# A change to a kernel

A Trainium2 kernel in raw Bass for eight cores. Each change is traced through the code before it is run; then its result is given, and at the end why.

## The inputs

From the reference program:

~~~python
D_MODEL = 1024
BATCH = 4
SEQ = 8192
DEPTH = 4
CHUNK = 64
EXPAND = 2
D_MIX = EXPAND * D_MODEL
D_A = D_MIX // 2
D_B = D_MIX - D_A
D_C = D_MIX // 2
D_D = D_MIX - D_C
POOL_WINDOWS = (2, 4, 8, 16)
N_POOL_GROUPS = len(POOL_WINDOWS)
POOL_GROUP = D_A // N_POOL_GROUPS
SHORT_CONV = 3
SGU_BLOCK = 128
SGU_HEADS = 4
SGU_HEAD_DIM = D_C // SGU_HEADS
CONF_CONV = 31
IN_EVEN = 2 * D_A + 4 * D_B
IN_ODD = 3 * D_C + 3 * D_D
N_EVEN = (DEPTH + 1) // 2
N_ODD = DEPTH // 2
DEEPNORM_ALPHA = (2 * DEPTH) ** 0.25
DEEPNORM_BETA = (8 * DEPTH) ** -0.25
LN_EPS = 1e-5
kernel_name = "hybrid_pool_conv_sgu_conformer_deepnorm"
def setup_inputs(seed: int = 0) -> dict:
    key = jax.random.key(seed)
    ks = jax.random.split(key, 20)
    f32 = jnp.float32
    nrm = lambda k, shp, sc: (jax.random.normal(k, shp, f32) * sc).astype(f32)
    return {
        "x": nrm(ks[0], (BATCH, SEQ, D_MODEL), 1.0),
        "ln_g": 1.0 + nrm(ks[1], (DEPTH, D_MODEL), 0.02),
        "ln_b": nrm(ks[2], (DEPTH, D_MODEL), 0.02),
        "w_in_even": nrm(ks[3], (N_EVEN, D_MODEL, IN_EVEN), D_MODEL ** -0.5),
        "w_out_even": nrm(ks[4], (N_EVEN, D_MIX, D_MODEL), DEEPNORM_BETA * D_MIX ** -0.5),
        "pool_w": nrm(ks[5], (N_EVEN, N_POOL_GROUPS, POOL_GROUP, POOL_GROUP), POOL_GROUP ** -0.5),
        "pool_scale": 1.0 + nrm(ks[6], (N_EVEN, D_A), 0.1),
        "sconv_w": nrm(ks[7], (N_EVEN, SHORT_CONV, D_B), SHORT_CONV ** -0.5),
        "sconv_b": nrm(ks[8], (N_EVEN, D_B), 0.02),
        "w_in_odd": nrm(ks[9], (N_ODD, D_MODEL, IN_ODD), D_MODEL ** -0.5),
        "w_out_odd": nrm(ks[10], (N_ODD, D_MIX, D_MODEL), DEEPNORM_BETA * D_MIX ** -0.5),
        "sgu_ln_g": 1.0 + nrm(ks[11], (N_ODD, D_C), 0.02),
        "sgu_ln_b": nrm(ks[12], (N_ODD, D_C), 0.02),
        "sgu_w": nrm(ks[13], (N_ODD, SGU_HEADS, SGU_BLOCK, SGU_BLOCK), SGU_BLOCK ** -0.5),
        "sgu_b": 1.0 + nrm(ks[14], (N_ODD, SGU_HEADS, SGU_BLOCK), 0.01),
        "dconv_w": nrm(ks[15], (N_ODD, CONF_CONV, D_D), CONF_CONV ** -0.5),
        "dconv_b": nrm(ks[16], (N_ODD, D_D), 0.02),
        "dnorm_g": 1.0 + nrm(ks[17], (N_ODD, D_D), 0.02),
        "dnorm_b": nrm(ks[18], (N_ODD, D_D), 0.02),
    }
~~~

## The kernel

This version passes the check below. Parts that the changes do not touch are left out, as marked.

~~~python
import numpy as np
from contextlib import ExitStack
import concourse.bass as bass
import concourse.mybir as mybir
from concourse.bass_utils import run_bass_kernel_spmd
F32 = mybir.dt.float32
BF16 = mybir.dt.bfloat16
AF = mybir.ActivationFunctionType
ALU = mybir.AluOpType
D = 1024
NT = 4096
HIN = 144
ALPHA = float((2 * 4) ** 0.25)
EPS = 1e-5
POOL_W = (2, 4, 8, 16)
STS = [(0, 768), (768, 1664), (1664, 2560), (2560, 3328), (3328, 4096)]
HX = (144, 128, 64, 32)
HO = (128, 128, 32, 0)
HZ = (0, 128, 0, 32)
ZH = 128
NB = (NT + ZH) // 16
WX = 912
WO = 896
FG = (3, 2, 1, 0)
SEQ = [(l, s) for l in range(4) for s in range(len(STS))]
NK = len(SEQ)
# ... lines 27 to 29 left out
    def add(name, n):
        nonlocal pos
        lay[name] = pos
        pos += n
# ... lines 34 to 44 left out
COL, NCOL = col_layout()
def halves(lo, hi):
    m = (lo + hi) // 2
    return [(lo, m), (m, hi)]
def subtiles(s, e, halo):
    out = [(-halo, halo)] if (s == 0 and halo) else []
    return out + [(t, 128) for t in range(s, e, 128)]
def in_subs(l, s):
    a, b = STS[s]
    if l == 0 and s == 0:
        return [(-144, 32), (-128, 128)] + subtiles(a, b, 0)
    return subtiles(a, b, HX[l])
def hc(l, s):
    return HX[l] if s == 0 else 0
def out_subs(l, s):
    a, b = STS[s]
    if l % 2 == 0:
        return [(n, [(0, n, t, 1)]) for (t, n) in subtiles(a, b, HO[l])]
    ho = HO[l] if s == 0 else 0
    W4 = (b - a + ho) // 4
    lst = []
    for c in range(0, 4 * W4, 128):
        segs = []
        p = c
        while p < c + 128:
            f, B = p // W4, p % W4
            m = min(W4 - B, c + 128 - p)
            segs.append((p - c, m, a - ho + 4 * B + f, 4))
            p += m
        lst.append((128, segs))
    return lst
def even_dims(l, s):
    a, e = STS[s]
    n0 = e - a
    hx, ho = (HX[l], HO[l]) if s == 0 else (0, 0)
    return hx + n0, ho + n0, hx - ho, hx
def odd_dims(l, s):
    a, e = STS[s]
    n0 = e - a
    if s == 0:
        return n0 + HZ[l], n0 + HO[l], HZ[l], HO[l]
    return n0, n0, 0, 0
class Sig:
    def __init__(self, name, table, step=1):
        self.name = name
        self.step = step
        self.n = 0
        self.sem = None
        self.values = table.setdefault(name, {})
    def up(self, *key):
        self.n += self.step
        if key:
            self.values[key] = self.n
        return self.step
    def mark(self, *key):
        self.values[key] = self.n
    def at(self, *key):
        return self.values.get(key, 0)
class Eng:
    def __init__(self, e):
        self.e = e
        self.seen = {}
    def wait_ge(self, sig, value):
        if value > self.seen.get(sig.name, 0):
            self.seen[sig.name] = value
            self.e.wait_ge(sig.sem, value)
class Dry:
    def __getattr__(self, name):
        return lambda *a, **k: self
UNITS = [(k, u) for k, (l, s) in enumerate(SEQ) for u in (list(range(8)) + [11, 10, 9, 8] if l % 2 == 0 else list(range(12)))]
class Plan:
    def __init__(self):
        self.ev = []
# ... lines 118 to 123 left out
        self.pace = 1
        self.unit = 0
        self.rb = 0
        self.rslot = {}
# ... lines 128 to 130 left out
    def add(self, *e):
        self.ev.append(e)
    def tload(self, k, idx):
        self.tile_no[k, idx] = len(self.tile_no)
        self.add("Tload", k, idx)
    def give(self, item):
        if item[0] == "cast":
            n = self.ncast
            self.ncast += 1
            self.cast_no[item[1]] = n
            self.add("cast", n, item[1])
            self.made.add(item[1])
        else:
            self.add(*item)
            self.made.add(item)
    def ticks(self, lst, n):
        if lst and n:
            self.add("mark", self.ntick)
            self.ntick += 1
        for _ in range(n):
            if lst:
                self.give(lst.pop(0))
    def tick(self):
        self.ticks(self.urgent, 2)
        n = min(self.pace, self.quota)
        self.quota -= n
        self.ticks(self.bg, n)
    def need(self, names):
        while any(x not in self.made for x in names):
            self.give(self.urgent.pop(0) if self.urgent else self.bg.pop(0))
    def unit_pieces(self, l, u):
        if l % 2 == 0 and u >= 8:
            return [("wsc", l, u, 0), ("wsc", l, u, 1), ("fs", l // 2, u - 8)]
        if l == 0:
            return [("w0", u)]
        return [("wsc", l, u, pc) for pc in range(4)]
    def load_unit(self, j):
        if j >= len(UNITS):
            return
        k, u = UNITS[j]
        l, s = SEQ[k]
        if l == 0 and s == 0 and u < 8:
            self.add("Wcp", j)
            if u + 2 < 8:
# ... lines 175 to 177 left out
        else:
            self.need(self.unit_pieces(l, u))
            self.add("W", j)
    def next_unit(self):
        self.unit += 1
        return self.unit - 1
    def rload(self, k, idx):
        self.rslot[k, idx] = self.rb
        self.rb += 1
        self.add("Rload", k, idx)
    def preload(self, k):
        if k + 1 < NK:
            l, s = SEQ[k + 1]
            for idx in range(min(4, len(in_subs(l, s)))):
                self.tload(k + 1, idx)
    def fuse(self, i, g):
        self.need([("fl", i, 8), ("fl", i, 2 * g), ("fl", i, 2 * g + 1)])
        self.add("fuse", i, g)
        self.made.add(("fs", i, g))
    def lcast(self, l):
        return [("cast", ("wsc", l, u, pc)) for u in range(8 if l % 2 == 0 else 12) for pc in range(4)]
    def ga(self, l):
        return [("cast", ("wsc", l, 8 + j, hf)) for j in FG for hf in range(2)]
    def taps(self, i):
        return [("cast", ("wsc", "taps", i, q)) for q in range(8)]
    def fuse_loads(self, i):
        return [("cast", ("fl", i, 8))] + [("cast", ("fl", i, 2 * g + m2)) for g in FG for m2 in range(2)]
    def even(self, k):
        l, s = SEQ[k]
        for q in range(8):
            if k == 0 and q >= 4:
                self.fuse(0, FG[q - 4])
            if l == 0 and s == 2 and q % 2 == 1:
                self.fuse(1, FG[q // 2])
            if s == 3 and q == 1:
                self.add("oload", l // 2)
            if s == 3 and q == 4:
                self.add("oset", l // 2)
            j = self.next_unit()
# ... lines 217 to 237 left out
    def tap(self, k, q):
        self.need([("wsc", "taps", SEQ[k][0] // 2, q)])
        self.add("tap", k, q)
    def c(self, k, u, qq, j):
        self.add("c", k, u, qq, j)
        if qq == 1:
            self.load_unit(j + 3)
    def odd(self, k):
# ... lines 246 to 290 left out
        for u in range(2):
            j = self.next_unit()
            for c in range(4):
                self.add("g", k, u, c, j)
                if u == 0 and c % 2 == 1:
                    q = 6 + c // 2
                    self.add("czR", k, q - 2)
# ... lines 298 to 300 left out
                    self.add("czW", k, q)
                if u == 1 and c % 2 == 1:
                    self.add("czR", k, 6 + c // 2)
                if u == 1 and c >= 2:
                    self.add("sqr", k, c + 2)
            self.load_unit(j + 3)
            self.ticks(self.urgent, 4)
        self.preload(k)
        for u in range(4):
            j = self.next_unit()
            for qq in range(2):
# ... lines 312 to 321 left out
                else:
                    self.add("step", k, 2 * n - 4)
                    if n < 7:
                        self.add("step", k, 2 * n - 3)
        if k + 1 < NK and SEQ[k + 1][0] % 2 == 1:
            self.tap(k + 1, 0)
            self.tap(k + 1, 1)
    def t_one(self, k, idx):
        self.add("T", k, idx)
        if idx + 4 < len(in_subs(*SEQ[k])):
            self.tload(k, idx + 4)
    def out_one(self, kp, idx):
        subs = out_subs(*SEQ[kp])
        if idx + 2 < len(subs):
            self.rload(kp, idx + 2)
        self.add("o", kp, idx)
        if SEQ[kp][0] % 2 == 1:
            self.ticks(self.bg, 2)
    def build(self):
# ... lines 341 to 345 left out
        for k in range(NK + 1):
# ... lines 347 to 389 left out
            else:
                self.odd(k)
        assert not self.bg and not self.urgent
        return self
def build_program():
    plan = Plan().build()
    table = {}
    emit(Dry(), plan, table, True)
    nc = bass.Bass("TRN2", target_bir_lowering=False, dynamic_dma_scratch_size=8192)
    emit(nc, plan, table, False)
    return nc
class Region:
    def __init__(self, area, off, shape, dt):
        n = 1
        for v in shape:
            n *= v
        size = n * (2 if dt is BF16 else 4)
        self.end = off + -(-size // 256) * 256
        a = area[:, off // 2:(off + size) // 2]
        if dt is F32:
            a = a.bitcast(F32)
        if len(shape) == 2:
            a = a.rearrange("p (a b) -> p a b", a=shape[0])
        self.ap = a
def emit(nc, plan, table, dry):
    real = bass.Bass("TRN2", target_bir_lowering=False, dynamic_dma_scratch_size=8192) if dry else nc
    with ExitStack() as st:
        emit_in(real, plan, table, dry, st)
def emit_in(nc, plan, table, dry, st):
    def dram(name, shape, dt, kind):
        return nc.dram_tensor(name, list(shape), dt, kind=kind).ap()
# ... lines 421 to 439 left out
    xs_b = dram("xs_b", [128 + NT, D], F32, "Internal")
    wu_s = dram("wu_s", [4, 12, 128, 4096], BF16, "Internal")
    wt_s = dram("wt_s", [2, 8, 128, 768], BF16, "Internal")
    zd = dram("zd", [8, 128, 16, NB], BF16, "Internal")
    czd = dram("czd", [8, 128 * WO], BF16, "Internal")
    def sb(name, shape, dt):
        return st.enter_context(nc.sbuf_tensor(name, list(shape), dt))
# ... lines 447 to 460 left out
    Bias = sb("Bias", [128, 8, 128], F32)
    wbuf = sb("wbuf", [128, 3, 8, 512], BF16)
    xb16 = sb("xb16", [128, 4, D], BF16)
    xT = sb("xT", [128, 8, WX], BF16)
# ... lines 465 to 472 left out
    def reg(shape, dt, at=None):
        nonlocal pos
        r = Region(area, pos if at is None else at, shape, dt)
        if at is None:
            pos = r.end
        return r.ap
# ... lines 479 to 482 left out
    dd = [reg([WO], F32, mark + i * 3584) for i in range(3)]
    s1 = [reg([WO], BF16, mark + 10752 + i * 1792) for i in range(2)]
    zp = [reg([16, WO // 16 + 2], BF16) for _ in range(2)]
    cz = [reg([16, WO // 16], BF16) for _ in range(2)]
    th = [reg([512], BF16) for _ in range(2)]
    sgc = [reg([512], BF16) for _ in range(2)]
    t1 = reg([WO], F32)
    t2 = th
    at_sum = pos
    ssum = reg([WO], F32)
    ssq = reg([WO], F32)
    reg([WO], BF16)
    sqb = [reg([WO], BF16, at_sum + i * 1792) for i in range(5)] + [reg([WO], BF16, mark + 14336 + i * 1792) for i in range(3)]
    pos = 0
    fz = reg([8, 1024], BF16)
    fpw = reg([8, 256], BF16)
    fst = reg([8, 256], BF16)
    ez = [reg([2 + WX], BF16) for _ in range(2)]
    hsb = [reg([456], BF16) for _ in range(2)]
    sgb = [reg([456], BF16) for _ in range(2)]
    gm = [reg([WO], BF16) for _ in range(2)]
    X = [reg([16 + WX], F32) for _ in range(2)]
    SA = [reg([16 + WX], F32) for _ in range(2)]
    SB = reg([16 + WX], F32)
    acc = [reg([WO], F32) for _ in range(2)]
    sga = [reg([WO], BF16) for _ in range(2)]
    wsf = reg([512], F32, 0)
    bsg = reg([1024], F32, 2048)
    sgr = reg([512], F32, 6144)
    maskT = reg([128], F32, 8192)
    ps = st.enter_context(nc.psum_tensor("ps", [128, 8 * 512], F32))
    def bank(b):
        return ps[:, b * 512:(b + 1) * 512]
    def col(name, idx=0):
        c = COL[name] + idx
        return colp[:, c:c + 1]
    every = []
    def sig(name, step=1):
        s = Sig(name, table, step)
        if not dry:
            s.sem = st.enter_context(nc.semaphore(name))
        every.append(s)
        return s
    mm = sig("mm_done")
    ac = sig("act_done")
    dv = sig("dve_done")
    po = sig("pool_done")
    c_rep, c_colp, c_corr = (sig(n, 16) for n in ("rep_in", "colp_in", "corr_in"))
    x_in = [sig("x_in%d" % i, 16) for i in range(4)]
    r_in = [sig("r_in%d" % i, 16) for i in range(3)]
    y_out = [sig("y_out%d" % i, 16) for i in range(3)]
    w_in = [sig("w_in%d" % i, 16) for i in range(3)]
    w_f32 = [[sig("w_f32_%d%d" % (i, pc), 16) for pc in range(4)] for i in range(2)]
    w_back = [sig("w_back%d" % i, 16) for i in range(3)]
    cast = [sig("cast%d" % i, 16) for i in range(8)]
    fused = sig("fused_out", 16)
    taps_in = [sig("taps_in%d" % i, 16) for i in range(2)]
    z_out = [sig("z_out%d" % i, 16) for i in range(2)]
    z_in = [sig("z_in%d" % i, 16) for i in range(2)]
    cz_out = [sig("cz_out%d" % i, 16) for i in range(2)]
    cz_in = [sig("cz_in%d" % i, 16) for i in range(2)]
    set_in = [sig("set_in%d" % i, 16) for i in range(4)]
    lng_in, lnb_in = sig("lng_in", 16), sig("lnb_in", 16)
    x_of = [(xin, HIN), (xs_a, 128), (xs_b, 128), (xs_a, 128)]
    y_of = [(xs_a, 128), (xs_b, 128), (xs_a, 128), (out, 0)]
    tile_of = {n: key for key, n in plan.tile_no.items()}
    rows_of = {n: key for key, n in plan.rslot.items()}
    banks = table.setdefault("banks", {})
    def casted(name):
        n = plan.cast_no[name]
        return cast[n % 8], cast[n % 8].at(n)
    def stores_of(k):
        n = len(out_subs(*SEQ[k]))
        return [(y_out[plan.rslot[k, idx] % 3], ("y", k, idx)) for idx in range(n - 3, n)]
    def tile_rows(k, idx):
        l, s = SEQ[k]
        t0, n = in_subs(l, s)[idx]
        t, off = x_of[l]
        a = t[t0 + off:t0 + off + n, :]
        return a.rearrange("(i t) d -> i t d", i=32) if l % 2 else a.rearrange("(t i) d -> i t d", i=32)
    def phase_rows(k, idx, f):
        l, s = SEQ[k]
        t0, n = in_subs(l, s)[idx]
        t, off = x_of[l]
        return t[t0 + off:t0 + off + n, :].rearrange("(b f) d -> f b d", f=4)[f, :, :]
    def seg_rows(t, off, seg):
        _, m, t0, step = seg
        r = t0 + off
        if step == 1:
            return t[r:r + m, :]
        f = r % 4
        return t[r - f:r - f + 4 * m, :].rearrange("(b f) d -> f b d", f=4)[f, :, :]
    def kq_order(l):
        if l % 2 == 0:
            return list(range(8, 16)) + [6, 7, 4, 5, 2, 3, 0, 1]
        return list(range(6)) + list(range(8, 14)) + [6, 7, 14, 15]
    def tensor(e):
        pe = Eng(e)
        ring = 0
        held = set()
        owner = [None] * 8
        early = {}
        tiles = {}
        def take(by, *key):
            nonlocal ring
            while ring % 8 in held:
                ring += 1
            b = ring % 8
            ring += 1
            if owner[b]:
                pe.wait_ge(owner[b][0], owner[b][0].at(*owner[b][1]))
            owner[b] = (by, key)
            banks[key] = b
            return b
        def proj(key, by, slot, c0, cols):
            b = take(by, *key)
            for kc in range(8):
                a = cols(kc)
                n = a.free_size() if len(a.shape) == 2 else a.shape[1] * a.shape[2] * a.shape[3]
                i = e.matmul(bank(b)[:, 0:n], lhsT=wbuf[:, slot, kc, c0:c0 + 128], rhs=a, start=kc == 0, stop=kc == 7)
            i.then_inc(mm.sem, mm.up(*key))
        def flat(lo, hi):
            return lambda kc: xT[:, kc, lo:hi]
        def phased(k, fh):
            Wz, Wo, _, _ = odd_dims(*SEQ[k])
            h = Wz - Wo
            return lambda kc: xT[:, kc, h:h + Wo].rearrange("p (c f b) -> p f c b", f=4, b=32)[:, 2 * fh:2 * fh + 2, :, :]
        def unit_ready(k, j):
            l, _ = SEQ[k]
            if j < 8:
                pe.wait_ge(po, po.at("wcp", j, 3))
            else:
                pe.wait_ge(w_in[j % 3], w_in[j % 3].at("w", j))
            pe.wait_ge(dv, dv.at("T", k, len(in_subs(*SEQ[k])) - 1))
        def out_products(kp, idx, ks, first, last):
            l, _ = SEQ[kp]
            subs = out_subs(*SEQ[kp])
            n = subs[idx][0]
            c0 = sum(m[0] for m in subs[:idx])
            for h in range(2):
                b = early[kp, idx][h]
                for kq in ks:
                    if l == 0:
                        by = po if kq % 2 == 0 else ac
                        pe.wait_ge(by, by.at("wo0", kq))
                    else:
                        pe.wait_ge(*casted(("wout", l, kq)))
                    pe.wait_ge(dv, dv.at("cc", kp, kq))
                    i = e.matmul(bank(b)[0:n, 0:512], lhsT=concat[:, kq, c0:c0 + n], rhs=wout[:, kq, h * 512:(h + 1) * 512], start=kq == first, stop=kq == last)
                if ks[-1] == last:
                    i.then_inc(mm.sem, mm.up("o", kp, idx, h))
        for ev in plan.ev:
            what = ev[0]
            if what == "v":
                _, k, idx, j0, j1 = ev
                l, s = SEQ[k]
                c0 = in_subs(l, s)[idx][0] - STS[s][0] + hc(l, s)
                bs = [take(ac, "v", k, idx, gg) for gg in range(2)]
                for gg, j in enumerate((j0, j1)):
                    pe.wait_ge(w_in[j % 3], w_in[j % 3].at("w", j))
                    pe.wait_ge(dv, dv.at("T", k, idx))
                    for kc in range(8):
                        i = e.matmul(bank(bs[gg])[:, 0:512], lhsT=xT[:, kc, c0:c0 + 128], rhs=wbuf[:, j % 3, kc, :], start=kc == 0, stop=kc == 7)
                    i.then_inc(mm.sem, mm.up("v", k, idx, gg))
            elif what == "vend":
                _, k, j0, j1 = ev
                mm.mark("unit", j0)
                mm.mark("unit", j1)
            elif what == "oe":
                _, kp, idx = ev
                early[kp, idx] = [take(dv, "o", kp, idx, h) for h in range(2)]
                held.update(early[kp, idx])
                out_products(kp, idx, list(range(8)), 0, 15)
            elif what == "o":
                _, kp, idx = ev
                order = kq_order(SEQ[kp][0])
                ks = order
                if (kp, idx) in early:
                    ks = order[8:]
                else:
                    early[kp, idx] = [take(dv, "o", kp, idx, h) for h in range(2)]
                out_products(kp, idx, ks, order[0], order[15])
                held.difference_update(early[kp, idx])
            elif what == "b1":
                _, k, q, j = ev
                Wx, _, _, _ = even_dims(*SEQ[k])
                unit_ready(k, j)
                for hi_, (lo, hi) in enumerate(halves(0, Wx)):
                    proj(("h", k, q, hi_), ac, j % 3, 0, flat(lo, hi))
                    proj(("C", k, q, hi_), dv, j % 3, 128, flat(lo, hi))
            elif what == "b2":
                _, k, q, j = ev
                _, Wo, ox, _ = even_dims(*SEQ[k])
                for hi_, (lo, hi) in enumerate(halves(0, Wo)):
                    proj(("gb", k, q, hi_), ac, j % 3, 256, flat(ox + lo, ox + hi))
                    proj(("B", k, q, hi_), dv, j % 3, 384, flat(ox + lo, ox + hi))
                mm.mark("unit", j)
            elif what == "a":
                _, k, g, j = ev
                Wx, Wo, ox, _ = even_dims(*SEQ[k])
                unit_ready(k, j)
                for qq in range(2):
                    for hi_, (lo, hi) in enumerate(halves(0, Wx)):
                        proj(("xa", k, g, qq, hi_), ac, j % 3, qq * 128, flat(lo, hi))
                for qq in range(2):
                    for hi_, (lo, hi) in enumerate(halves(0, Wo)):
                        proj(("ga", k, g, qq, hi_), ac, j % 3, 256 + qq * 128, flat(ox + lo, ox + hi))
                mm.mark("unit", j)
            elif what == "fuse":
                _, i_, g = ev
                pe.wait_ge(*casted(("fl", i_, 8)))
                for k2 in range(2):
                    pe.wait_ge(*casted(("fl", i_, 2 * g + k2)))
                for kc in range(8):
                    b = take(dv if kc % 2 else ac, "fuse", i_, g, kc)
# ... lines 698 to 700 left out
            elif what == "oset":
                _, i_ = ev
                pe.wait_ge(dv, dv.at("mask", i_))
                pe.wait_ge(po, po.at("ones"))
                for n in (1, 2):
                    pe.wait_ge(set_in[n], set_in[n].at("set", i_))
                for q in range(8):
                    hd = q // 2
# ... lines 709 to 711 left out
                    i.then_inc(mm.sem, mm.up("bias", i_, q))
                pe.wait_ge(c_colp, c_colp.at("colp"))
                b = take(dv, "dbm", i_)
                for q in range(8):
                    i = e.matmul(bank(b)[:, 0:1], lhsT=onesF[:], rhs=col("db%d" % i_, q), start=q == 0, stop=q == 7)
                i.then_inc(mm.sem, mm.up("dbm", i_))
            elif what == "d":
# ... lines 719 to 725 left out
                for fh in range(2):
                    proj(("th", k, q, fh), ac, j % 3, qq * 256, phased(k, fh))
                    proj(("z", k, q, fh), dv, j % 3, qq * 256 + 128, phased(k, fh))
                mm.mark("unit", j)
            elif what == "g":
                _, k, u, c, j = ev
                unit_ready(k, j)
                for fh in range(2):
                    proj(("gd", k, u * 4 + c, fh), ac, j % 3, c * 128, phased(k, fh))
                mm.mark("unit", j)
            elif what == "c":
                _, k, u, qq, j = ev
# ... lines 738 to 747 left out
                n0 = len(in_subs(*SEQ[k])) - nch
                pe.wait_ge(ac, ac.at("v", k, n0 + nch - 1, 1))
                pe.wait_ge(dv, dv.at("mask", SEQ[k][0] // 2))
                for c in range(nch):
                    i = e.matmul(bank(bs[c // 4])[:, (c % 4) * 128:(c % 4) * 128 + 128], lhsT=vn[:, c, q * 128:(q + 1) * 128], rhs=wsT[:, u, :], start=True, stop=True)
                i.then_inc(mm.sem, mm.up("sgu", k, q))
                for fh in range(2):
                    proj(("u", k, q, fh), dv, j % 3, qq * 256 + 128, phased(k, fh))
                mm.mark("unit", j)
            elif what == "cv":
                _, k, q = ev
                _, Wo, _, _ = odd_dims(*SEQ[k])
                Bc = Wo // 16
                pe.wait_ge(z_in[q % 2], z_in[q % 2].at("z", k, q))
                if k == SEQ.index((1, 0)):
                    pe.wait_ge(po, po.at("zpad", k, q % 2))
                pe.wait_ge(dv, dv.at("exp", k, q))
                for gp in range(2):
                    b = take(ac, "cz", k, q, gp)
                    for g8 in range(8):
                        g = gp * 8 + g8
                        for d in range(3):
                            i = e.matmul(bank(b)[:, g8 * Bc:(g8 + 1) * Bc], lhsT=wc[q % 2][:, g * 3 + d, :], rhs=zp[q % 2][:, g, 2 - d:2 - d + Bc], start=d == 0, stop=d == 2)
                    i.then_inc(mm.sem, mm.up("cz", k, q, gp))
                mm.mark("cv", k, q)
            elif what == "stat":
                _, k = ev
                _, Wo, _, _ = odd_dims(*SEQ[k])
                H = Wo // 2
                for h in range(2):
                    b1 = take(ac, "mean", k, h)
                    b2 = take(dv, "var", k, h)
                    for q in range(8):
                        pe.wait_ge(cz_in[q % 2], cz_in[q % 2].at("cz", k, q))
                        i = e.matmul(bank(b1)[:, 0:H], lhsT=onesB, rhs=concat[:, 8 + q, h * H:(h + 1) * H], start=q == 0, stop=q == 7)
                    i.then_inc(mm.sem, mm.up("mean", k, h))
                    pe.wait_ge(ac, ac.at("sq", k, 7))
                    for q in range(8):
                        i = e.matmul(bank(b2)[:, 0:H], lhsT=onesB, rhs=sqb[q][:, h * H:(h + 1) * H], start=q == 0, stop=q == 7)
                    i.then_inc(mm.sem, mm.up("var", k, h))
    def scalar(e):
        act = Eng(e)
        nth = 0
        th_free = [None, None]
        act.wait_ge(c_colp, c_colp.at("colp"))
        for ev in plan.ev:
            what = ev[0]
            if what == "v":
                _, k, idx, _, _ = ev
                l, s = SEQ[k]
                vi = (in_subs(l, s)[idx][0] - STS[s][0]) // 128 + (1 if s == 0 and HX[l] == 128 else 0)
                slot = stat_slot("v", k, idx)
                act.wait_ge(po, po.at("vnm", k, idx))
                for gg in range(2):
                    act.wait_ge(mm, mm.at("v", k, idx, gg))
                    e.activation(out=vn[:, vi, gg * 512:(gg + 1) * 512], in_=bank(banks["v", k, idx, gg]), func=AF.Identity,
                                 scale=mvt[:, slot, 2:3], bias=mvt[:, slot, 3:4]).then_inc(ac.sem, ac.up("v", k, idx, gg))
            elif what == "o":
                _, kp, idx = ev
                n = out_subs(*SEQ[kp])[idx][0]
                slot = stat_slot("o", kp, idx)
                a = rbuf[0:n, plan.rslot[kp, idx] % 3, :]
                act.wait_ge(dv, dv.at("on", kp, idx))
                act.wait_ge(po, po.at("ors", kp, idx))
                e.activation(out=a, in_=a, func=AF.Copy, scale=mvt[0:n, slot, 2:3]).then_inc(ac.sem, ac.up("oa", kp, idx))
            elif what == "wo0" and ev[1] % 2:
                kq = ev[1]
                act.wait_ge(r_in[kq % 3], r_in[kq % 3].at("wo0", kq))
                act.wait_ge(po, po.at("wcp", 7, 3))
                e.activation(out=wout[:, kq, :], in_=rbuf[:, kq % 3, :], func=AF.Copy).then_inc(ac.sem, ac.up("wo0", kq))
            elif what == "b1":
                _, k, q, _ = ev
                l, s = SEQ[k]
                Wx, _, _, hx = even_dims(l, s)
                z = ez[q % 2]
                if s > 0:
                    act.wait_ge(dv, dv.at("cc", k, 8 + q - 2) if q >= 2 else dv.at("cc", k - 1, 8 + q + 6))
                    act.wait_ge(ac, ac.at("zh", k - 1, q))
                    e.activation(out=z[:, 0:2], in_=zh[:, q, :], func=AF.Copy).then_inc(ac.sem, ac.up("z0", k, q))
                for hi_, (lo, hi) in enumerate(halves(0, Wx)):
                    act.wait_ge(mm, mm.at("h", k, q, hi_))
                    if q > 0:
                        act.wait_ge(dv, dv.at("C", k, q - 1, hi_))
                    elif k > 0:
                        act.wait_ge(dv, dv.at("blockend", k - 1))
                    e.activation(out=hsb[hi_][:, 0:hi - lo], in_=bank(banks["h", k, q, hi_])[:, 0:hi - lo], func=AF.Copy).then_inc(ac.sem, ac.up("h", k, q, hi_))
                act.wait_ge(dv, dv.at("z", k, q))
                e.activation(out=zh[:, q, :], in_=z[:, Wx:Wx + 2], func=AF.Copy).then_inc(ac.sem, ac.up("zh", k, q))
            elif what == "conv3":
                _, k, q = ev
                l, s = SEQ[k]
                i_ = l // 2
                _, Wo, ox, _ = even_dims(l, s)
                act.wait_ge(dv, dv.at("z", k, q))
                if s > 0:
                    act.wait_ge(ac, ac.at("z0", k, q))
                if q >= 2:
                    act.wait_ge(dv, dv.at("cc", k, 8 + q - 2))
                e.activation(out=acc[q % 2][:, 0:Wo], in_=ez[q % 2][:, 2 + ox:2 + ox + Wo], func=AF.Identity,
                             scale=col("cw%d" % i_, 16 + q), bias=col("cb%d" % i_, q)).then_inc(ac.sem, ac.up("acc", k, q))
            elif what == "b2":
                _, k, q, _ = ev
                _, Wo, _, _ = even_dims(*SEQ[k])
                for hi_, (lo, hi) in enumerate(halves(0, Wo)):
                    act.wait_ge(mm, mm.at("gb", k, q, hi_))
                    if q > 0:
                        act.wait_ge(dv, dv.at("B", k, q - 1, hi_))
                    e.activation(out=sgb[hi_][:, 0:hi - lo], in_=bank(banks["gb", k, q, hi_])[:, 0:hi - lo], func=AF.Silu).then_inc(ac.sem, ac.up("gb", k, q, hi_))
            elif what == "a":
                _, k, g, _ = ev
                l, s = SEQ[k]
                Wx, Wo, _, hx = even_dims(l, s)
                for qq in range(2):
                    q = 2 * g + qq
                    if g < 3:
                        act.wait_ge(dv, dv.at("pl", k, 2 * (g + 1) + qq))
                    if s > 0:
                        act.wait_ge(ac, ac.at("hist", k - 1, q))
                        e.activation(out=X[qq][:, 0:16], in_=hist[:, q, :], func=AF.Copy).then_inc(ac.sem, ac.up("x0", k, q))
                    for hi_, (lo, hi) in enumerate(halves(0, Wx)):
                        act.wait_ge(mm, mm.at("xa", k, g, qq, hi_))
                        e.activation(out=X[qq][:, 16 + lo:16 + hi], in_=bank(banks["xa", k, g, qq, hi_])[:, 0:hi - lo], func=AF.Copy).then_inc(ac.sem, ac.up("xa", k, g, qq, hi_))
# ... lines 870 to 877 left out
            elif what == "fuse":
                _, i_, g = ev
                if (i_, g) != (0, 3):
                    act.wait_ge(fused, fused.at(i_, g + 1) if g < 3 else fused.at(0, 0))
                for kc in range(0, 8, 2):
                    act.wait_ge(mm, mm.at("fuse", i_, g, kc))
# ... lines 884 to 937 left out
            elif what == "fin1":
                k = ev[1]
                _, Wo, _, _ = odd_dims(*SEQ[k])
                H = Wo // 2
# ... lines 942 to 964 left out
    nstat = {}
    for ev in plan.ev:
        if ev[0] in ("v", "o"):
            nstat[ev[0:3]] = len(nstat)
    stat_at = {n: key for key, n in nstat.items()}
    def stat_slot(*key):
        return nstat[key] % 4
    def vector(e):
# ... lines 973 to 988 left out
        for ev in plan.ev:
# ... lines 990 to 992 left out
            elif what == "T":
# ... lines 994 to 996 left out
                c0 = t0 - STS[s][0] + hc(l, s)
                sl = plan.tile_no[k, idx] % 4
                dve.wait_ge(x_in[sl], x_in[sl].at("x", k, idx))
                if idx == 0 and k > 0:
                    dve.wait_ge(mm, mm.at("unit", unit_end[k - 1]))
                if k == 0 and idx == 1:
                    dve.wait_ge(dv, dv.n)
                e.transpose(out=xT[:, :, c0:c0 + n].rearrange("p k (t i) -> p t k i", i=32),
# ... lines 1005 to 1008 left out
            elif what == "o":
# ... lines 1010 to 1012 left out
                slot = stat_slot("o", kp, idx)
                rb = plan.rslot[kp, idx] % 3
                dve.wait_ge(r_in[rb], r_in[rb].at("r", kp, idx))
                for h in range(2):
# ... lines 1017 to 1024 left out
            elif what == "b1":
# ... lines 1026 to 1037 left out
                for hi_, (lo, hi) in enumerate(halves(0, Wx)):
                    dve.wait_ge(mm, mm.at("C", k, q, hi_))
                    dve.wait_ge(ac, ac.at("h", k, q, hi_))
                    e.tensor_tensor(out=z[:, 2 + lo:2 + hi], in0=bank(banks["C", k, q, hi_])[:, 0:hi - lo], in1=hsb[hi_][:, 0:hi - lo], op=ALU.mult).then_inc(dv.sem, dv.up("C", k, q, hi_))
                if s == 0 and l == 2:
                    dve.wait_ge(dv, dv.n)
                    e.tensor_scalar(out=z[:, 2:2 + hx], in0=z[:, 2:2 + hx], scalar1=col("flag"), scalar2=None, op0=ALU.mult).then_inc(dv.sem, dv.up())
# ... lines 1045 to 1063 left out
            elif what == "a":
# ... lines 1065 to 1071 left out
                for qq in range(2):
# ... lines 1073 to 1075 left out
                    if g < 3:
                        dve.wait_ge(dv, dv.at("cc", k, 2 * (g + 1) + qq))
                    if s == 0 and l == 2:
                        dve.wait_ge(ac, ac.at("hist", k, q))
                        e.tensor_scalar(out=x[:, 16:16 + hx], in0=x[:, 16:16 + hx], scalar1=col("flag"), scalar2=None, op0=ALU.mult).then_inc(dv.sem, dv.up())
# ... lines 1081 to 1104 left out
            elif what == "fuse":
                _, i_, g = ev
                if (i_, g) != (0, 3):
                    dve.wait_ge(fused, fused.at(i_, g + 1) if g < 3 else fused.at(0, 0))
                for kc in range(1, 8, 2):
                    dve.wait_ge(mm, mm.at("fuse", i_, g, kc))
# ... lines 1111 to 1177 left out
            elif what == "fin1":
                k = ev[1]
                _, Wo, _, _ = odd_dims(*SEQ[k])
                H = Wo // 2
# ... lines 1182 to 1191 left out
            elif what == "step":
# ... lines 1193 to 1205 left out
                if c == 10:
                    dv.mark("blockend", k)
    unit_end = {UNITS[j][0]: j for j in range(len(UNITS))}
    th_slot = {}
    for ev in plan.ev:
        if ev[0] == "d":
            Wz, Wo, _, _ = odd_dims(*SEQ[ev[1]])
            for part in ([2] if Wz > Wo else []) + [0, 1]:
                th_slot["z", ev[1], ev[2], part] = len(th_slot) % 2
    def gpsimd(e):
# ... lines 1216 to 1218 left out
        e.memset(smalls[:, 1:2], EPS).then_inc(po.sem, po.up("ones"))
        for ev in plan.ev:
            what = ev[0]
            if what == "Tload":
                _, k, idx = ev
                l, s = SEQ[k]
                _, n = in_subs(l, s)[idx]
                g = plan.tile_no[k, idx]
                if g >= 4:
                    pool.wait_ge(dv, dv.at("T", *tile_of[g - 4]))
# ... lines 1229 to 1231 left out
                for q in range(4):
                    if l % 2 and n == 32:
                        for f in range(4):
                            e.dma_start(out=xb16[q * 32 + f * 8:q * 32 + f * 8 + 8, g % 4, 0:256],
# ... lines 1236 to 1241 left out
            elif what == "cast":
                _, n, name = ev
                c = cast[n % 8]
                if name[1] == "taps":
                    o = wt_s[name[2], name[3]]
                    i = taps_d[name[2], name[3]]
                elif name[0] == "wsc":
                    _, l, u, pc = name
                    if l % 2 == 0 and u >= 8:
                        o = wu_s[l, u].rearrange("p (k n) -> p k n", k=8)[:, pc * 4:(pc + 1) * 4, 256:512]
                        i = wGA_d[l // 2, u - 8].rearrange("p (k n) -> p k n", k=8)[:, pc * 4:(pc + 1) * 4, :]
                    else:
                        o = wu_s[l, u][:, pc * 1024:(pc + 1) * 1024]
                        i = (wO_d if l % 2 else wB_d)[l // 2, u][:, pc * 1024:(pc + 1) * 1024]
                elif name[0] == "wout":
# ... lines 1257 to 1270 left out
            elif what == "Wcp":
                j = ev[1]
                if j >= 3:
                    pool.wait_ge(mm, mm.at("unit", j - 3))
                    pool.wait_ge(w_back[j % 3], w_back[j % 3].at(j - 3))
                f = wout[:, (j % 2) * 8:(j % 2) * 8 + 8, :].bitcast(F32).rearrange("p a b -> p (a b)")
                o = wbuf[:, j % 3, :, :].rearrange("p k n -> p (k n)")
                for pc in range(4):
                    sl = slice(pc * 1024, (pc + 1) * 1024)
                    pool.wait_ge(w_f32[j % 2][pc], w_f32[j % 2][pc].at(j))
                    e.tensor_copy(out=o[:, sl], in_=f[:, sl]).then_inc(po.sem, po.up("wcp", j, pc))
            elif what == "wo0" and ev[1] % 2 == 0:
                kq = ev[1]
                pool.wait_ge(r_in[kq % 3], r_in[kq % 3].at("wo0", kq))
# ... lines 1285 to 1294 left out
            elif what == "o":
# ... lines 1296 to 1298 left out
                slot = stat_slot("o", kp, idx)
                rb = plan.rslot[kp, idx] % 3
                pool.wait_ge(dv, dv.at("stats", "o", kp, idx))
                e.tensor_tensor(out=mvt[0:n, slot, 2:3], in0=mvt[0:n, slot, 1:2], in1=smalls[0:n, 0:1], op=ALU.pow).then_inc(po.sem, po.up("ors", kp, idx))
# ... lines 1303 to 1320 left out
                    pool.wait_ge(dv, dv.at("dc", k, c))
                    e.tensor_tensor(out=a, in0=a, in1=ssq[:, 0:Wo], op=ALU.mult).then_inc(po.sem, po.up("dd", k, c))
    def sync(e):
        sp = Eng(e)
        e.dma_start(out=rep8[:], in_=rep_d).then_inc(c_rep.sem, c_rep.up("rep"))
        e.dma_start(out=colp[:], in_=colpack_d).then_inc(c_colp.sem, c_colp.up("colp"))
        e.dma_start(out=corr[:].rearrange("p g t -> p (g t)"), in_=corr_d).then_inc(c_corr.sem, c_corr.up("corr"))
        for ev in plan.ev:
            what = ev[0]
            if what == "Rload":
                _, kp, idx = ev
                l = SEQ[kp][0]
                n, segs = out_subs(*SEQ[kp])[idx]
                g = plan.rslot[kp, idx]
                if g >= 3:
                    y = y_out[g % 3]
                    sp.wait_ge(y, y.at("y", *rows_of[g - 3]))
                else:
                    for kq in (13, 14, 15):
                        by = po if kq % 2 == 0 else ac
                        sp.wait_ge(by, by.at("wo0", kq))
                if l > 0:
                    for y, key in stores_of(kp - 5):
                        sp.wait_ge(y, y.at(*key))
                src, off = x_of[l]
                r = r_in[g % 3]
                for sg in segs:
                    e.dma_start(out=rbuf[sg[0]:sg[0] + sg[1], g % 3, :], in_=seg_rows(src, off, sg)).then_inc(r.sem, r.up("r", kp, idx))
            elif what == "wo0":
                kq = ev[1]
                if kq >= 3:
                    by = po if (kq - 3) % 2 == 0 else ac
                    sp.wait_ge(by, by.at("wo0", kq - 3))
                r = r_in[kq % 3]
                e.dma_start(out=rbuf[:, kq % 3, :], in_=wout_d[0][:, kq * 1024:(kq + 1) * 1024]).then_inc(r.sem, r.up("wo0", kq))
            elif what == "Wstage":
                u = ev[1]
                f = wout[:, (u % 2) * 8:(u % 2) * 8 + 8, :].bitcast(F32).rearrange("p a b -> p (a b)")
                for pc in range(4):
                    sl = slice(pc * 1024, (pc + 1) * 1024)
                    if u >= 2:
                        sp.wait_ge(po, po.at("wcp", u - 2, pc))
                    if u == 1:
                        sp.wait_ge(x_in[2], x_in[2].at("x", 0, 2))
                    c = w_f32[u % 2][pc]
                    e.dma_start(out=f[:, sl], in_=wB_d[0, u][:, sl]).then_inc(c.sem, c.up(u))
            elif what == "Wback":
                j = ev[1]
                sp.wait_ge(po, po.at("wcp", j, 3))
                c = w_back[j % 3]
                e.dma_start(out=wu_s[0, j], in_=wbuf[:, j % 3, :, :].rearrange("p k n -> p (k n)")).then_inc(c.sem, c.up(j))
            elif what == "W":
                j = ev[1]
                k, u = UNITS[j]
                l, _ = SEQ[k]
                for name in plan.unit_pieces(l, u):
                    if name[0] == "wsc":
                        sp.wait_ge(*casted(name))
                    elif name[0] == "fs":
                        sp.wait_ge(fused, fused.at(*name[1:]))
                    else:
                        sp.wait_ge(w_back[u % 3], w_back[u % 3].at(u))
                sp.wait_ge(mm, mm.at("unit", j - 3))
                if j - 3 < 8:
                    sp.wait_ge(w_back[j % 3], w_back[j % 3].at(j - 3))
                if j >= 11:
                    sp.wait_ge(w_in[j % 3], w_in[j % 3].at("w", j - 3))
                c = w_in[j % 3]
                e.dma_start(out=wbuf[:, j % 3, :, :].rearrange("p k n -> p (k n)"), in_=wu_s[l, u]).then_inc(c.sem, c.up("w", j))
            elif what == "fuse":
                _, i_, g = ev
                sp.wait_ge(ac, ac.at("fuse", i_, g, 6))
                sp.wait_ge(dv, dv.at("fuse", i_, g, 7))
                e.dma_start(out=wu_s[2 * i_, 8 + g].rearrange("p (k n) -> p k n", k=8)[:, :, 0:256], in_=fst).then_inc(fused.sem, fused.up(i_, g))
            elif what == "oload":
                i_ = ev[1]
                sp.wait_ge(dv, dv.at("blockend", SEQ.index((2 * i_, 3)) - 1))
                sp.wait_ge(mm, mm.at("fuse", 1, 0, 7))
                o = (wsf, bsg, sgr[0:1, :], maskT)
                i = (wsT_d[i_], sgb_d[i_:i_ + 1, :].partition_broadcast(128), sgub_d[i_:i_ + 1, :], maskT_d)
                for n in range(4):
                    e.dma_start(out=o[n], in_=i[n]).then_inc(set_in[n].sem, set_in[n].up("set", i_))
            elif what == "lnload":
                l = ev[1]
                if l > 0:
                    kp = SEQ.index((l, 0)) - 1
                    last = len(out_subs(*SEQ[kp])) - 1
                    sp.wait_ge(dv, dv.at("on", kp, last))
                    sp.wait_ge(po, po.at("ob", kp, last))
                e.dma_start(out=lng[:], in_=lng_d[l:l + 1, :].partition_broadcast(128)).then_inc(lng_in.sem, lng_in.up(l))
                e.dma_start(out=lnb[:], in_=lnb_d[l:l + 1, :].partition_broadcast(128)).then_inc(lnb_in.sem, lnb_in.up(l))
            elif what == "tap":
                _, k, q = ev
                i_ = SEQ[k][0] // 2
                sp.wait_ge(*casted(("wsc", "taps", i_, q)))
                if q >= 2:
                    sp.wait_ge(dv, dv.at("exp", k, q - 2))
                elif SEQ[k][1] > 0:
                    sp.wait_ge(dv, dv.at("exp", k - 1, q + 6))
                c = taps_in[q % 2]
                sp.wait_ge(c, c.n)
                e.dma_start(out=wtap[:, q % 2, :], in_=wt_s[i_, q]).then_inc(c.sem, c.up("tap", k, q))
            elif what == "d":
                _, k, q, _ = ev
                l, s = SEQ[k]
                Wz, _, hz, _ = odd_dims(l, s)
                b0 = (STS[s][0] - hz + ZH) // 16
                sp.wait_ge(dv, dv.at("zq", k, q))
                c = z_out[q % 2]
                sp.wait_ge(c, c.n)
                e.dma_start(out=zd[q, :, :, b0:b0 + Wz // 16], in_=concat[:, 8 + q, 0:Wz].rearrange("p (f b) -> p f b", f=16)).then_inc(c.sem, c.up("z", k, q))
            elif what == "zR":
                _, k, q = ev
                l, s = SEQ[k]
                _, Wo, _, ho = odd_dims(l, s)
                Bc = Wo // 16
                b0 = (STS[s][0] - ho + ZH) // 16
                p0 = 2 if b0 < 2 else 0
                sp.wait_ge(z_out[q % 2], z_out[q % 2].at("z", k, q))
# ... lines 1440 to 1478 left out
_CACHE = {}
def _get_program():
    if "nc" not in _CACHE:
        _CACHE["nc"] = build_program()
    return _CACHE["nc"]
def _unit(w, cols):
    sub = w[:, cols]
    n = sub.shape[1]
    return np.ascontiguousarray(sub.reshape(4, 8, 32, n).transpose(0, 2, 1, 3)).reshape(128, 8 * n)
# ... lines 1488 to 1492 left out
    def blk(base, q):
        return base + q * 128 + np.arange(128)
# ... lines 1495 to 1526 left out
    def cols8(v):
        return np.asarray(v, f).reshape(8, 128).T
# ... lines 1529 to 1560 left out
def kernel(**inputs):
    nc = _get_program()
    maps = prepare_inputs(**inputs)
    res = run_bass_kernel_spmd(nc, maps, core_ids=list(range(8)))
    outp = np.empty((4, 8192, D), np.float32)
    for c in range(8):
        b, hf = c // 2, c % 2
        outp[b, hf * NT:(hf + 1) * NT] = res.results[c]["out"]
    return outp
~~~

## The check

Each version is built for the chip and then run in the instruction-level simulator with its race detector on. The run must end, and the outputs must be finite and agree with the reference within bounds. A version can fail by a data race, a semaphore race, a deadlock, NaN or inf, wrong values, a read of memory that it has not written, or a refusal by the build. The simulator fills memory that was never written with NaN and refuses most reads of bytes that still belong to an earlier tile.

## Change 1, to the kernel above

~~~diff
--- before.py
+++ after.py
@@ -815,6 +815,24 @@
                 act.wait_ge(r_in[kq % 3], r_in[kq % 3].at("wo0", kq))
                 act.wait_ge(po, po.at("wcp", 7, 3))
                 e.activation(out=wout[:, kq, :], in_=rbuf[:, kq % 3, :], func=AF.Copy).then_inc(ac.sem, ac.up("wo0", kq))
+            elif what == "W" and UNITS[ev[1]][0] > 0:
+                j = ev[1]
+                k, u = UNITS[j]
+                l, _ = SEQ[k]
+                for name in plan.unit_pieces(l, u):
+                    if name[0] == "wsc":
+                        act.wait_ge(*casted(name))
+                    elif name[0] == "fs":
+                        act.wait_ge(fused, fused.at(*name[1:]))
+                    else:
+                        act.wait_ge(w_back[u % 3], w_back[u % 3].at(u))
+                act.wait_ge(mm, mm.at("unit", j - 3))
+                if j - 3 < 8:
+                    act.wait_ge(w_back[j % 3], w_back[j % 3].at(j - 3))
+                if j >= 11:
+                    act.wait_ge(w_in[j % 3], w_in[j % 3].at("w", j - 3))
+                c = w_in[j % 3]
+                e.dma_start(out=wbuf[:, j % 3, :, :].rearrange("p k n -> p (k n)"), in_=wu_s[l, u]).then_inc(c.sem, c.up("w", j))
             elif what == "b1":
                 _, k, q, _ = ev
                 l, s = SEQ[k]
@@ -1369,7 +1387,7 @@
                 sp.wait_ge(po, po.at("wcp", j, 3))
                 c = w_back[j % 3]
                 e.dma_start(out=wu_s[0, j], in_=wbuf[:, j % 3, :, :].rearrange("p k n -> p (k n)")).then_inc(c.sem, c.up(j))
-            elif what == "W":
+            elif what == "W" and UNITS[ev[1]][0] == 0:
                 j = ev[1]
                 k, u = UNITS[j]
                 l, _ = SEQ[k]
~~~

### Trace

1. Hunks.
 - Hunk 1, `scalar`: adds a branch `elif what == "W" and UNITS[ev[1]][0] > 0`. It waits on cast, `fused` or `w_back`, then on `mm` "unit", then on `w_in`. It issues the DMA `wu_s[l, u]` to `wbuf[:, j % 3]` and counts it with `c.up("w", j)` on `w_in[j % 3]`.
 - Hunk 2, `sync`: the old `W` branch now takes only units with `UNITS[j][0] == 0`. It touches the same buffer and the same three semaphores.

2. Who handles which unit. `UNITS` has twelve entries per k and `NK` is 20, so j runs 0..239. For k = 0, j = 0..7 have u < 8 and go through `self.add("Wcp", j)`, which does not use `w_in`. The rest of k = 0 is j = 8, 9, 10, 11 (u = 11, 10, 9, 8), loaded by `W` and left on sync. j = 12..239 move to the scalar queue. Each event is therefore issued exactly once, and none is lost or doubled.

3. Legality. The Trainium skill's DMA page says that DMAs issued from ACT are HWDGE like those from SP. The copy is BF16 to BF16, DRAM to SBUF, 128 partitions, with no cast or transpose. No new memory is allocated. This closes.

4. Does the moved load lose a wait that guarded `wbuf`?
 - j = 12, slot 0: it waits `mm.at("unit", 9)`, so unit 9's matmuls have read the slot. `j - 3 < 8` is false for all moved j (j - 3 >= 9), so no `Wback` read of the slot is pending. `j >= 11` holds, so it also waits `w_in[0].at("w", 9)`.
 - j = 126: it waits unit 123 and `w_in[0]` at 123.
 - j = 239: it waits unit 236 and `w_in[2]` at 236.
 All waits were copied, and the new `Eng` has its own `seen`, so none is skipped because SP had already made it.

5. Does the source in DRAM have its writers ordered? For l = 0, u < 8, the name is `("w0", u)`, and `act.wait_ge(w_back[u % 3], w_back[u % 3].at(u))` covers the store from sync. For u >= 8 the two `wsc` casts and `fused.at(...)` cover both column halves. Odd layers wait four casts. Each is a completion semaphore, not queue order. Data ordering closes.

6. Can ACT be blocked at `W` by something that itself needs a later ACT event? Engines walk `plan.ev` in one order. In `odd`, `self.load_unit(j + 3)` follows the `g` events of unit j, and in `c` it follows the second `c` event. `W` for j + 3 thus waits for matmuls whose events stand earlier. `need` also puts the cast before `self.add("W", j)`. For `b1`, `b2` and `a`, the ACT evacuations printed sit in the same event as their products. The evacuation of `cz` and parts of `even` are left out, so this cannot be closed for every bank, but no printed line shows a cycle here.

7. How the counts on `w_in` are formed. `up` does `self.n += self.step` and then `self.values[key] = self.n`. The value is given when the Python line is executed, and each engine function walks the whole plan before the next one does. There is one `Sig` per slot, `w_in = [sig("w_in%d" % i, 16) for i in range(3)]`. Until now one function, `sync`, made all its `up` calls, so count order equalled issue order. Now two functions make them. Is the recorded number still the number the chip reaches?

8. The functions stand in the order `tensor`, `scalar`, `vector`, `gpsimd`, `sync`, with no decorator. The lines that call them are left out (in the part after `sync`). If they are called in the order of definition, `scalar` counts first.
 - Slot 0: `scalar` gives j = 12 the value 16, j = 15 the value 32, and so on to j = 237, the 76th, with 1216. Then `sync` gives j = 9 the value 1232.
 - Slot 1: j = 13..238 take 16..1216, and j = 10 takes 1232.
 - Slot 2: j = 14..239 take 16..1216, then j = 8 takes 1232 and j = 11 takes 1248.
 The dry pass stores these in `table`, and the real pass repeats them.

9. Following those numbers on the machine. Sync issues j = 8 into slot 2, and `w_in[2]` reaches 16. PE at unit 8 executes `pe.wait_ge(w_in[j % 3], w_in[j % 3].at("w", j))` with value 1232. Sync at j = 11 waits `w_in[2].at("w", 8)`, again 1232. ACT at j = 12 waits for unit 9, which PE cannot reach, and then `w_in[0]` at 1232. The remaining increments of slot 2 come from ACT's j = 14 onward and sync's j = 11, all behind these waits. The semaphore stays at 16, and PE, sync and ACT all stop.

10. The other order. If `sync` is called before `scalar`, slot 0 gets j = 9 → 16, j = 12 → 32; slot 1 gets j = 10 → 16, j = 13 → 32; slot 2 gets j = 8 → 16, j = 11 → 32, j = 14 → 48. These match issue order on the chip. The wait on j - 3 before each load keeps two in-flight loads from sharing a semaphore, the hazard that the Trainium skill's DMA page describes for two DMAs on one count. In that order no semaphore race appears and the numbers agree.

11. Do printed lines show which order is used? `at` reads the completed table, so any call order served the old kernel. The order of definition is the only printed evidence, and it puts `scalar` before `sync`. The printed `up` calls on other DMA signals such as `r_in`, `fused` and `w_back` each come from one engine function, so the old code gives no sign of relying on sync being counted early.

12. Weighing. Buffer and DRAM ordering survive the move. The count of a semaphore shared by two emitters does not, if emission follows definition order. Then the first k = 0 load through `w_in`, unit 8, asks for 1232 where 16 arrives, on every schedule. The residual doubt is the unseen call order. The forecast is a hang at the end of the first block, with PE waiting on `w_in[2]`.

Verdict before the run: it deadlocks (chance of passing: 29 in 100).

### Result

The version deadlocked.

~~~text
DeadlockException: Deadlock detected!
simulate(): machine quiescent with 5 timeline(s) still parked — deadlock:
  Core 0: ACT waits for PE, PE waits for ACT.
  Core 0: ACT is stuck at I-27337 (EventSemaphore, just before kernel.py:887): mm_done (Sem100) is 96 and must be >= 97. PE I-737 (Matmult, kernel.py:602) would add 1, but comes 9 instructions after I-728, where PE is stuck; 2433 more instructions would add to it.
  Core 0: PE is stuck at I-728 (EventSemaphore, just before kernel.py:602): w_in2 (Sem119) is 16 and must be >= 1232. ACT I-27449 (DMACopy, kernel.py:835) would add 16, but comes 112 instructions after I-27337, where ACT is stuck; 76 more instructions would add to it.
  Core 0: SP is stuck at I-43399 (EventSemaphore, just before kernel.py:1407): mm_done (Sem100) is 96 and must be >= 104. PE I-737 (Matmult, kernel.py:602) would add 1, but comes 9 instructions after I-728, where PE is stuck; 2433 more instructions would add to it.
  Core 0: PL is stuck at I-40901 (EventSemaphore, just before kernel.py:1304): r_in1 (Sem112) is 16 and must be >= 32. SP I-43403 (DMACopy, kernel.py:1373) would add 16, but comes 4 instructions after I-43399, where SP is stuck; 58 more instructions would add to it.
  Core 0: DVE is stuck at I-32813 (EventSemaphore, just before kernel.py:1105): act_done (Sem101) is 66 and must be >= 68. ACT I-27338 (Activation, kernel.py:887) would add 1, but comes 1 instruction after I-27337, where ACT is stuck; 2116 more instructions would add to it.
~~~

## Trying a fix

Steps 8 and 9 found it. PE is parked on `w_in2` at 16 needing 1232, the number that `scalar` counting 76 loads (1216) before `sync` counts j = 8 gives. The count must follow plan order whoever issues, so it is taken once from `plan.ev`, ahead of the engine functions.

~~~diff
--- before.py
+++ after.py
@@ -533,4 +533,7 @@
     y_out = [sig("y_out%d" % i, 16) for i in range(3)]
     w_in = [sig("w_in%d" % i, 16) for i in range(3)]
+    for ev in plan.ev:
+        if ev[0] == "W":
+            w_in[ev[1] % 3].up("w", ev[1])
     w_f32 = [[sig("w_f32_%d%d" % (i, pc), 16) for pc in range(4)] for i in range(2)]
     w_back = [sig("w_back%d" % i, 16) for i in range(3)]
@@ -833,5 +836,5 @@
                     act.wait_ge(w_in[j % 3], w_in[j % 3].at("w", j - 3))
                 c = w_in[j % 3]
-                e.dma_start(out=wbuf[:, j % 3, :, :].rearrange("p k n -> p (k n)"), in_=wu_s[l, u]).then_inc(c.sem, c.up("w", j))
+                e.dma_start(out=wbuf[:, j % 3, :, :].rearrange("p k n -> p (k n)"), in_=wu_s[l, u]).then_inc(c.sem, c.step)
             elif what == "b1":
                 _, k, q, _ = ev
@@ -1405,5 +1408,5 @@
                     sp.wait_ge(w_in[j % 3], w_in[j % 3].at("w", j - 3))
                 c = w_in[j % 3]
-                e.dma_start(out=wbuf[:, j % 3, :, :].rearrange("p k n -> p (k n)"), in_=wu_s[l, u]).then_inc(c.sem, c.up("w", j))
+                e.dma_start(out=wbuf[:, j % 3, :, :].rearrange("p k n -> p (k n)"), in_=wu_s[l, u]).then_inc(c.sem, c.step)
             elif what == "fuse":
                 _, i_, g = ev
~~~

Unit 8 now waits for 16, j = 11 for 32 and j = 14 for 48, in both passes. The waits on j - 3 keep the two issuers in that order on each semaphore. The remaining risk is the one of step 6: ACT, held at `W` for a unit's matmuls, may owe PE a bank from a later event, in lines that are left out. That is judged less likely than a pass. Chance of passing: 80 in 100.

The patched version passed the check.

The run confirms the cure, and step 6's doubt about left-out lines did not come true in the simulator. The patched version was not run on a chip. Units with k > 0 stay on the scalar queue, and no source line that waits is added or removed. Which waits are emitted does change, because `Eng.wait_ge` leaves out a value that is not above the last one it has seen. "j = 11 for 32" holds for PE at unit 11; sync's own wait before it issues j = 11 is for 16. No other printed DMA signal has two emitters.

## Why change 1 failed

A wait's target must be the count that the chip's increments reach in their own order. `up` fixes it when the Python line runs, so it follows emission order; the rule comes from the code and the message. Before the change `sync` alone counted `w_in`, in the plan's order, and that made both orders one. The unreachable target is in the emitted program, so by the code a chip would hang too (not run).

The trace in hindsight. The forecast was right. Steps 7 to 9 decided it, and the arithmetic of step 8 holds.

Step 9 places two engines wrongly. "ACT at j = 12 waits for unit 9" is false: ACT is stuck earlier, at `mm_done` 97, with 96 reached. "Sync at j = 11 waits" for 1232 is not where SP stops: it stops on `mm_done` 104, likely the end of unit 8, which stands before that wait in the branch.

Step 4 is false of the emitted program where it says that j = 126 and j = 239 wait on `w_in` at j - 3. ACT's `seen` holds 1232 on slot 0 from j = 12 and 1248 on slot 2 from j = 14, so the targets 608 and 1200 emit no wait. The patched counts rise with j, so those waits are emitted there.

Steps 8 and 11 rested on a left-out call order. The target 1232 settles it, so the alternative in step 10 did not occur. Step 6 left part of ACT open; the patched version settles that doubt for the simulator. In step 11, "any call order served the old kernel" goes too far: `scalar` indexes `banks[...]`, which `take` in `tensor` fills, so in the dry pass `tensor` had to run before `scalar`. That says nothing of `scalar` against `sync`.

To carry over. When a DMA moves to another engine's queue but keeps a semaphore whose targets are counted at emission, check that the counting order across the emitting functions matches the order in which the increments occur, or that each counter has one emitter.
